# A change to a kernel

A Trainium2 kernel in Tile. Each change is traced through the code before it is run; then its result is given, and at the end why.

## The inputs

From the reference program:

~~~python
D_MODEL = 1024
BATCH = 1
SEQ = 512
DEPTH = 1
N_META = 16
CHUNK = 128
PAD = CHUNK - N_META
RET_HEADS = 4
RET_DK = D_MODEL // RET_HEADS
RET_DV = 2 * RET_DK
SB_HEADS = D_MODEL // 64
SB_DH = 64
D_FF = -(-8 * D_MODEL // (3 * 256)) * 256
ROPE_BASE = 10000.0
NORM_EPS = 1e-6
GN_EPS = 1e-5
PROJ_SPLIT = (
    RET_HEADS * RET_DK,
    RET_HEADS * RET_DK,
    RET_HEADS * RET_DV,
    RET_HEADS * RET_DV,
    SB_HEADS * SB_DH,
    SB_HEADS * SB_DH,
    SB_HEADS * SB_DH,
    D_MODEL,
    D_MODEL,
)
PROJ_WIDTH = sum(PROJ_SPLIT)
kernel_name = "hybrid_retention_stickbreaking_block"
_drawn_inputs = setup_inputs
def setup_inputs(seed: int = 0) -> dict:
    key = jax.random.key(seed)
    ks = jax.random.split(key, 12)
    f32 = jnp.float32
    nrm = lambda k, shape, fan: jax.random.normal(k, shape, f32) * (fan ** -0.5)
    gain = lambda k: 1.0 + 0.02 * jax.random.normal(k, (DEPTH, D_MODEL), f32)
    return {
        "x": jax.random.normal(ks[0], (BATCH, SEQ, D_MODEL), f32),
        "meta_tokens": jax.random.normal(ks[1], (N_META, D_MODEL), f32),
        "w_in": nrm(ks[2], (DEPTH, D_MODEL, PROJ_WIDTH), D_MODEL),
        "w_ret_out": nrm(ks[3], (DEPTH, RET_HEADS * RET_DV, D_MODEL), RET_HEADS * RET_DV),
        "w_sb_out": nrm(ks[4], (DEPTH, SB_HEADS * SB_DH, D_MODEL), SB_HEADS * SB_DH),
        "w_out": nrm(ks[5], (DEPTH, D_MODEL, D_MODEL), D_MODEL),
        "w_ffn_in": nrm(ks[6], (DEPTH, D_MODEL, 2 * D_FF), D_MODEL),
        "w_ffn_out": nrm(ks[7], (DEPTH, D_FF, D_MODEL), D_FF),
        "norm_mix_pre": gain(ks[8]),
        "norm_mix_post": gain(ks[9]),
        "norm_ffn_pre": gain(ks[10]),
        "norm_ffn_post": gain(ks[11]),
    }
def setup_inputs(seed=0):
    import zlib
    import numpy as np
    out = dict(_drawn_inputs(seed))
    spreads = {}
    factors = {'norm_mix_post': 3.466, 'norm_ffn_pre': 3.518, 'norm_ffn_post': 4.904}
    for name, (base, spread) in spreads.items():
        noise = np.random.default_rng([zlib.crc32(name.encode()), seed]).standard_normal(out[name].shape)
        drawn = base * np.exp(spread * noise) if base else spread * noise
        out[name] = __import__('jax').numpy.asarray(drawn.astype(out[name].dtype))
    for name, factor in factors.items():
        out[name] = (out[name] * factor).astype(out[name].dtype)
    return out
~~~

## The kernel

This version passes the check below. Parts that the changes do not touch are left out, as marked.

~~~python
from contextlib import ExitStack
import numpy as np
import concourse.bass as bass
import concourse.tile as tile
from concourse import mybir
from concourse.masks import make_identity
from concourse._compat import with_exitstack
F32 = mybir.dt.float32
F32R = mybir.dt.float32r
AF = mybir.ActivationFunctionType
ALU = mybir.AluOpType
PSUM = bass.MemoryType.PSUM
P = 128
NM = 16
T = 512
L = NM + T
NT = T // P
D = 1024
KD = D // P
RH, DK, DV = 4, 256, 512
# ... lines 21 to 23 left out
O_RQ, O_RK, O_RV, O_RG = 0, 1024, 2048, 4096
O_SQ, O_SK, O_SV, O_GA, O_GB = 6144, 7168, 8192, 9216, 10240
LS = "left"
RS = "right"
# ... lines 28 to 46 left out
):
# ... lines 48 to 54 left out
    ps_a = ps_ac.enter_context(tc.tile_pool(name="ps_a", bufs=2, space=PSUM))
    def bank_p():
        return ps_p.tile([P, 512], F32, tag="p", name="pp")
    def bank_a():
        return ps_a.tile([P, 2, 512], F32, tag="a", name="pa")
# ... lines 60 to 62 left out
    wraw = ctx.enter_context(tc.tile_pool(name="wraw", bufs=2, side=LS, reuse_waits="tile"))
    wun = ctx.enter_context(tc.tile_pool(name="wun", bufs=5, side=LS, reuse_waits="tile"))
# ... lines 65 to 75 left out
    def lo_of(lo, src, hi):
        nc.vector.tensor_tensor(lo, src, hi.bitcast(F32), op=ALU.subtract)
    def split(hi, lo, src):
        nc.scalar.activation(hi, src, AF.Copy)
        lo_of(lo, src, hi)
    def load_units(src, kn, cn, views, wun=wun):
        raw = wraw.tile([P, kn, cn], F32, tag="raw", name="raw")
        nc.sync.dma_start(raw, src.rearrange("(k p) c -> p k c", p=P))
        res = []
        for ks, kl, cs, cl in views:
            wh = wun.tile([P, kl, cl], F32R, tag="wh", name="wh")
            wl = wun.tile([P, kl, cl], F32R, tag="wl", name="wl")
            split(wh, wl, raw[:, ks : ks + kl, cs : cs + cl])
# ... lines 89 to 93 left out
    def feat_mm(dst, unit, xh, xl, kn=KD):
        wh, wl = unit
# ... lines 96 to 99 left out
    def tok_mm(dst, units, xh, xl, first=True, last=True, k0=0):
        n = sum(u[0].shape[1] for u in units)
        i = 0
        for wh, wl in units:
            for kk in range(wh.shape[1]):
                k = k0 + i
                mm(dst, xh(k), wh[:, kk, :], start=(first and i == 0), stop=False)
                mm(dst, xh(k), wl[:, kk, :], start=False, stop=False)
                i += 1
                mm(dst, xl(k), wh[:, kk, :], start=False, stop=(last and i == n))
    def rstd_of(dst, ss, eps, scale, n=P):
        nc.vector.tensor_scalar(dst, ss, scale, eps, op0=ALU.mult, op1=ALU.add)
        nc.gpsimd.tensor_tensor(dst, dst, nhalf[:n], op=ALU.pow)
    H, KH = T // 2, KD // 2
    class Tokens:
        def __init__(self, xT, xL, off, h=H):
            self.xT, self.xL, self.off, self.h, self.sums = xT, xL, off, h, {}
        def quarter(self, i, j):
            k, t = slice(KH * i, KH * (i + 1)), slice(self.off + self.h * j, self.off + self.h * (j + 1))
            return self.xT[:, k, t], self.xL[:, k, t]
        def combine_rows(self, pool, temps):
            th = pool.tile([P, 4, KH, self.h], F32R, name="th", bufs=1)
            tl = pool.tile([P, 4, KH, self.h], F32R, name="tl", bufs=1)
            for n in range(4):
                self.sums[n + 1] = (th[:, n], tl[:, n])
            for k in range(KH):
                t, u = temps()
                b11, b12, b21, b22 = [
                    [v[:, k, :].bitcast(F32) for v in self.quarter(i, j)] for i in range(2) for j in range(2)
                ]
                sub = lambda eng, d, p, q: eng.tensor_tensor(d, p, q, op=ALU.subtract)
                add = lambda eng, d, p, q: eng.tensor_tensor(d, p, q, op=ALU.add)
                t1, t2, t3, t4 = [t[:, n, :] for n in range(4)]
                for eng, d, tmp, p, q in ((nc.vector, t1, u[:, 0, :], b12, b11), (nc.gpsimd, t3, u[:, 1, :], b22, b12)):
                    sub(eng, d, p[0], q[0])
                    sub(eng, tmp, p[1], q[1])
                    add(eng, d, d, tmp)
                for d, p, q in ((t2, b22, t1), (t4, b21, t2)):
                    sub(nc.vector, d, p[0], q)
                    add(nc.vector, d, d, p[1])
                split(th[:, :, k, :], tl[:, :, k, :], t)
        def combine(self, pool, temps):
            f32 = lambda b: (b[0].bitcast(F32), b[1].bitcast(F32))
            b11, b12, b21, b22 = [f32(self.quarter(i, j)) for i in range(2) for j in range(2)]
            t1, t2, t3, t4, u1, u3 = temps
            def differ(eng, dst, p, q, tmp):
                eng.tensor_tensor(dst, p[0], q[0], op=ALU.subtract)
                eng.tensor_tensor(tmp, p[1], q[1], op=ALU.subtract)
                eng.tensor_tensor(dst, dst, tmp, op=ALU.add)
            def less(eng, dst, p, t):
                eng.tensor_tensor(dst, p[0], t, op=ALU.subtract)
                eng.tensor_tensor(dst, dst, p[1], op=ALU.add)
            differ(nc.vector, t1, b12, b11, u1)
            differ(nc.gpsimd, t3, b22, b12, u3)
            less(nc.vector, t2, b22, t1)
            less(nc.vector, t4, b21, t2)
            for n, t in ((2, t2), (3, t3), (1, t1), (4, t4)):
                th = pool.tile([P, KH, H], F32R, name=f"th{n}", bufs=1)
                tl = pool.tile([P, KH, H], F32R, name=f"tl{n}", bufs=1)
                split(th, tl, t)
                self.sums[n] = (th, tl)
        def operand(self, name):
            h, l = self.quarter(int(name[1]) - 1, int(name[2]) - 1) if name[0] == "b" else self.sums[int(name[1])]
            return (lambda k: h[:, k, :]), (lambda k: l[:, k, :])
    PRODUCTS = [("a11", "b11"), ("a12", "b21"), ("s2", "t2"), ("s3", "t3"), ("s1", "t1"), ("s4", "b22"), ("a22", "t4")]
    def wun_split(v, low=None):
        wh = wun.tile([P, v.shape[1], v.shape[2]], F32R, tag="wh", name="wh")
        wl = wun.tile([P, v.shape[1], v.shape[2]], F32R, tag="wl", name="wl")
        nc.scalar.activation(wh, v, AF.Copy)
        (low or nc.vector).tensor_tensor(wl, v, wh.bitcast(F32), op=ALU.subtract)
        return wh, wl
    def feat_quarters(src, sums):
        raw = wraw.tile([P, KD, 2 * P], F32, tag="raw", name="raw")
# ... lines 173 to 178 left out
        nc.gpsimd.tensor_tensor(S1, A21, A22, op=ALU.add)
# ... lines 180 to 182 left out
        f, g = slice(0, KH), slice(KH, KD)
        a, b, c, d = wun_split(raw[:, :, 0:P]), wun_split(x), wun_split(y), wun_split(A22)
        cut = lambda u, k: (u[0][:, k, :], u[1][:, k, :])
        return dict(a11=cut(a, f), a12=cut(a, g), s2=cut(b, f), s3=cut(b, g), s1=cut(c, f), s4=cut(c, g), a22=d)
    def quarters_in_place(*srcs, low=None):
        raw = wraw.tile([P, KD, 2 * P], F32, tag="raw", name="raw")
# ... lines 189 to 194 left out
        nc.gpsimd.tensor_tensor(A22, A21, A22, op=ALU.add)
# ... lines 196 to 199 left out
        f, g = slice(0, KH), slice(KH, KD)
        at = lambda u, k: (u[0][:, k, :], u[1][:, k, :])
        return dict(a11=at(a, f), a12=at(a, g), s2=at(b, f), s4=at(b, g), s3=at(c, f), s1=at(c, g), a22=d)
    def tok_quarters(src, sums=None):
        raws = []
        for i in range(2):
            raw = wraw.tile([P, KH, 512], F32, tag="raw", name="raw")
# ... lines 207 to 213 left out
        if sums is None:
            u["a22"] = wun_split(A22)
            nc.gpsimd.tensor_tensor(A22, A21, A22, op=ALU.add)
# ... lines 217 to 219 left out
            u["s2"], u["s3"], u["s1"], u["s4"] = [wun_split(a) for a in (A11, A21, A22, A12)]
# ... lines 221 to 224 left out
        nc.gpsimd.tensor_tensor(A21, A21, A22, op=ALU.add)
        nc.gpsimd.tensor_tensor(x, A21, A11, op=ALU.subtract)
        nc.gpsimd.tensor_tensor(A12, A12, x, op=ALU.subtract)
        u["s2"], u["s3"], u["s1"] = wun_split(x), wun_split(y), wun_split(A21)
        u["s4"], u["a22"] = wun_split(A12), wun_split(A22)
        return u
    def seven(product, bank1, bank2, ub, after=lambda n: None):
# ... lines 232 to 234 left out
        nc.scalar.activation(ub[:, 1, :], p1, AF.Copy)
# ... lines 236 to 239 left out
        nc.vector.tensor_tensor(ub[:, 0:2, :], p, ub[:, 1:2, :].to_broadcast([P, 2, n]), op=ALU.add)
        p = bank1()
        product(3, p)
        nc.vector.tensor_tensor(ub[:, 2, :], p, ub[:, 1, :], op=ALU.add)
        p = bank1()
        product(4, p)
        nc.vector.tensor_tensor(ub[:, 1:4:2, :], p.rearrange("p (o n) -> p o n", o=1).to_broadcast([P, 2, n]), ub[:, 1:3, :], op=ALU.add)
# ... lines 247 to 250 left out
        nc.vector.tensor_tensor(ub[:, 1:3, :], p, ub[:, 1:3, :], op=ALU.add)
    def feat_seven(u, tok, ub):
# ... lines 253 to 255 left out
        one = iter([bank_p, bank_p, lambda: bank_a()[:, 0, :]])
        seven(product, lambda: next(one)()[:, :H], lambda: bank_b().rearrange("p (a b) -> p a b", a=2), ub)
    def tok_seven(u, tok, ub, **kw):
        def product(n, dst):
# ... lines 260 to 262 left out
            for s in range(2):
                ts_ = slice(s * P, (s + 1) * P)
                tok_mm(dst[:, s * 256 : (s + 1) * 256], [(wh, wl)], lambda k: xh(k)[:, ts_], lambda k: xl(k)[:, ts_])
        one = iter([bank_p, bank_p, bank_b])
        seven(product, lambda: next(one)(), bank_a, ub, **kw)
    hpool = ctx.enter_context(ExitStack())
    hn = hpool.enter_context(tc.tile_pool(name="hn", bufs=1, side=LS, reuse_waits="tile"))
    hT = hn.tile([P, KD, L], F32R, name="hT")
    hL = hn.tile([P, KD, L], F32R, name="hL")
    xm = hn.tile([P, KD, 48], F32R, name="xm")
    def xtok(k):
        return hT[:, k, NM:]
    def ltok(k):
        return hL[:, k, NM:]
# ... lines 277 to 279 left out
        for wh, wl in units:
# ... lines 281 to 286 left out
    mS_d = spill.tile([P, KD, T], F32, name="mS_d")
    gb_d = spill.tile([P, KD, T], F32, name="gb_d")
    ga_d = spill.tile([P, NGE, T], F32, name="ga_d")
    H2 = L // 2
    wide_c = ExitStack()
    wide_p = wide_c.enter_context(tc.tile_pool(name="wide", bufs=1, side=LS, reuse_waits="tile"))
    wide = Tokens(hT, hL, 0, H2)
    s2y = ExitStack()
    ypool = s2y.enter_context(tc.tile_pool(name="ypool", bufs=1, side=RS, reuse_waits="tile"))
    ysb = ypool.tile([P, KD, T], F32, name="ysb")
    class Work:
        def __init__(self):
            self.items, self.cur, self.units = [], None, {}
        def add(self, load, steps, due):
            self.items.append((load, steps, due))
        def step(self):
            while True:
                if self.cur is None:
                    if not self.items:
                        return 0
                    load, steps, self.due = self.items.pop(0)
                    if id(load) not in self.units:
                        self.units[id(load)] = load()
                    self.cur = steps(self.units.pop(id(load)))
# ... lines 311 to 319 left out
    def merge(main, work, cols):
        pieces = list(main)
        total = sum(w for w, _ in pieces)
        owed = 0.0
        for w, fn in pieces:
            fn()
            owed += cols * w / total
            while owed > 0:
                n = work.step()
# ... lines 329 to 331 left out
    def feat_steps(dst, unit, xh, xl, kn=KD):
        wh, wl = unit
        for k in range(kn):
            mm(dst, wh[:, k, :], xh(k), start=(k == 0), stop=False)
            mm(dst, wh[:, k, :], xl(k), start=False, stop=False)
            mm(dst, wl[:, k, :], xh(k), start=False, stop=(k == kn - 1))
            yield 3 * xh(k).shape[-1]
    def tok_steps(dst, units, xh, xl):
        n = sum(u[0].shape[1] for u in units)
        k = 0
        for wh, wl in units:
            for kk in range(wh.shape[1]):
# ... lines 344 to 347 left out
                yield 3 * wh.shape[-1]
    with tc.tile_pool(name="s2", bufs=2, side=RS, reuse_waits="tile") as s2:
        mask = s2.tile([P, L], F32, name="mask", bufs=1)
        nc.gpsimd.memset(mask, 0.0)
        nc.gpsimd.tensor_copy(mask[:, T - P + NM :], ident)
# ... lines 353 to 356 left out
        for i in range(NS):
            t = s2.tile([P, L + 2], F32, name=f"sm{i}", bufs=1)
            nc.gpsimd.memset(t[:, L : L + 2], 0.0)
            sms.append(t)
        for i in range(2):
            am = s2.tile([48, T], F32R, name=f"am{i}", bufs=1)
            nc.gpsimd.memset(am.bitcast(F32), 0.0)
            ams.append(am)
            vm = s2.tile([48, 4, P], F32R, name=f"vm{i}", bufs=1)
# ... lines 366 to 368 left out
        class Values:
            def __init__(self, c):
                self.c = c
            def load(self):
                c = self.c
                src = w_in[:, O_SV + 256 * c : O_SV + 256 * (c + 1)]
                self.vt = vts[c] = s2.tile([P, NT, 4, P], F32R, tag="vt", name="vt")
                self.units = load_units(src, KD, 256, [(0, 4, 0, 256), (4, 4, 0, 256)])
            def part(self, js):
                vt = self.vt
                for j in js:
                    ps = bank_p()[:, :256]
                    t0 = NM + j * P
                    yield from tok_steps(ps, self.units, lambda k: hT[:, k, t0 : t0 + P], lambda k: hL[:, k, t0 : t0 + P])
                    pv = ps.rearrange("p (h d) -> p h d", h=4)
                    split(vt[:, j, :, 0:DH], vt[:, j, :, DH:], pv)
            def tail(self, bank=bank_p):
                ps = bank()[:48, :256]
                k = 0
                for wh, wl in self.units:
                    for kk in range(4):
                        mm(ps, xm[:, k, :], wh[:, kk, :], start=(k == 0), stop=False)
                        mm(ps, xm[:, k, :], wl[:, kk, :], start=False, stop=(k == KD - 1))
                        k += 1
                        yield 2 * 256
                vs = s2.tile([NM, 256], F32, tag="vs", name="vs", bufs=1)
                nc.scalar.activation(vs, ps[32:48], AF.Copy)
                nc.vector.tensor_tensor(vs, ps[0:16], vs, op=ALU.add)
                vv = vs.rearrange("p (h d) -> p h d", h=4)
                vm = vms[self.c % 2]
                split(vm[0:16, :, 0:DH], vm[0:16, :, DH:], vv)
                nc.scalar.activation(vm[32:48, :, :], vm[0:16, :, :].bitcast(F32), AF.Copy)
            def whole(self):
                def steps(_):
                    yield from self.part(range(NT))
                    yield from self.tail()
# ... lines 405 to 471 stand in the diff
            qs, kd, kl = qks[p]
            q, kk = qs[hd], kd[hd]
            hs = slice(0, 64) if hd == 0 else slice(64, 128)
            n = NM + (i + 1) * P
            r0 = L - n
            ts_ = slice(i * P, (i + 1) * P)
            z = bank_a()
            if n > 512:
                for h in range(2):
                    cs = slice(264 * h, 264 * (h + 1))
                    mm(z[:, h, :264], q[:, ts_], kk[:, cs], start=True, stop=False)
                    mm(z[:, h, :264], q[hs, ts_], kl[hs, cs], start=False, stop=True)
                zv = z[:, :, :264]
                o3 = lambda t: t.rearrange("p (a b) -> p a b", a=2)
            else:
                zv = z[:, 0, :n]
                mm(zv, q[:, ts_], kk[:, :n], start=True, stop=False)
                mm(zv, q[hs, ts_], kl[hs, :n], start=False, stop=True)
# ... lines 490 to 492 left out
            nc.scalar.activation(o3(sm[:, r0:L]), zv, AF.Sigmoid, scale=-0.125)
            sp = s2.tile([P, n], F32, tag=f"sp{i}", name="sp", bufs=2)
            nc.scalar.activation(o3(sp), zv, AF.Sigmoid, scale=0.125)
            rev = sm[:, r0:L][:, ::-1]
            nc.vector.tensor_tensor_scan(rev, rev, mask[:, r0:][:, ::-1], 0.0, op0=ALU.mult, op1=ALU.max)
            nc.vector.tensor_tensor(sp, sp, sm[:, r0 + 1 : L + 1], op=ALU.mult)
            return sp
        def turn_meta(hd, att):
            am = ams[hd]
            pt = bank_b()
            for i in range(NT):
                turned(pt[:NM, i * P : (i + 1) * P], att[i][:, 0:NM], ident)
            nc.scalar.activation(am[0:16, :], pt[:NM, :], AF.Copy)
            lo_of(am[32:48, :], pt[:NM, :], am[0:16, :])
        def turn(j, att):
            w = T - j * P
            pt = bank_b()
            for i in range(j, NT):
                turned(pt[:, (i - j) * P : (i - j + 1) * P], att[i][:, NM + j * P : NM + (j + 1) * P], ident)
            ah = s2.tile([P, w], F32R, tag=f"ah{j}", name="ah", bufs=1 + (j > 1))
            al = s2.tile([P, w], F32R, tag=f"al{j}", name="al", bufs=1 + (j > 1))
            split(ah, al, pt[:, :w])
            return ah, al
        def values(p, hd, aT):
            hl = (2 * p + hd) % 4
            vt, vm, am = vts[p // 2], vms[(p // 2) % 2], ams[hd]
            y = bank_b()
            mm(y, vm[:, hl, :], am, start=True, stop=False)
            for n, j in enumerate((3, 2, 1, 0)):
                for t in range(2):
                    mm(y[:, j * P :], vt[:, j, hl, :], aT[j][t], start=False, stop=(n == NT - 1 and t == 1))
            a, b = (slice(0, 64), slice(64, 128)) if hd == 0 else (slice(64, 128), slice(0, 64))
            nc.scalar.activation(ysb[a, p, :], y[b], AF.Copy)
            nc.vector.tensor_tensor(ysb[a, p, :], y[a], ysb[a, p, :], op=ALU.add)
# ... lines 527 to 540 left out
                (1.0, z, 0, 3), (1.0, z, 0, 2), (0.8, z, 0, 1), (0.8, z, 0, 0),
                (1.0, z, 1, 3), (0.5, t, 0, 3), (0.5, t, 0, 2), (1.0, z, 1, 2), (1.0, t, 0, 1), (0.8, z, 1, 1),
                (1.2, tm, 0, 0), (1.2, t, 0, 0), (1.4, z, 1, 0), (0.8, pv, 0, 0),
                (0.5, t, 1, 3), (0.7, t, 1, 2), (1.0, t, 1, 1), (1.2, tm, 1, 0), (1.6, t, 1, 0), (0.5, pv, 1, 0),
            ]
            head = [(3.0, nop, 0, 0)] if p == 0 else []
            return [(w, lambda fn=fn, hd=hd, i=i: fn(hd, i)) for w, fn, hd, i in head + seq]
        NPAIR = SH // 2
        grow = s2.tile([KD, P], F32, name="grow", bufs=1)
        gcol = s2.tile([P, KD], F32, name="gcol", bufs=1)
        xts = [ysb[:, 2 * i : 2 * i + 2, :].rearrange("p a b -> p (a b)") for i in range(NT)]
        xts.append(xts[0])
        gps = bank_a()
        def xload(i):
            if i == NT:
                nc.sync.dma_start(xts[i][:NM], meta)
            else:
                nc.sync.dma_start(xts[i], x[i * P : (i + 1) * P, :])
        def innorm(i):
# ... lines 560 to 566 stand in the diff
            for j in range(2):
                hx = s2.tile([P, 512], F32, tag=("qa", "qb")[j], name="hx")
                cs = slice(512 * j, 512 * (j + 1))
                nc.vector.scalar_tensor_tensor(hx[:n], xt[:n, cs], ss[:n], gps[:n, j, :], op0=ALU.mult, op1=ALU.mult)
                pt = bank_b().rearrange("p (a b) -> p a b", a=4)
                for a in range(4):
                    turned(pt[:, a, :n], hx[:n, a * P : (a + 1) * P], ident[:n, :n])
                ks = slice(4 * j, 4 * j + 4)
                split(hT[:, ks, c0 : c0 + n], hL[:, ks, c0 : c0 + n], pt[:, :, :n])
        nc.sync.dma_start(grow, g_mix_pre.rearrange("o (k p) -> (o k) p", p=P))
        xload(0)
        pg = bank_b()
        turned(pg[:, :KD], grow, ident[:KD, :KD])
        nc.scalar.activation(gcol, pg[:, :KD], AF.Copy)
        for k in range(KD):
            turned(gps[:, k // 4, (k % 4) * P : (k % 4 + 1) * P], gcol[:, k : k + 1].to_broadcast([P, P]), ident)
        vals = [Values(0), Values(1)]
        innorm(0)
        vals[0].load()
        xload(1)
        vals[1].load()
        innorm(1)
        for i in range(2, NT + 1):
            xload(i)
        work = Work()
        qk_work(work, 0)
        for j in range(NT):
            for v in vals:
                for _ in v.part((j,)):
                    pass
            if j + 2 <= NT:
                innorm(j + 2)
        nc.vector.memset(xm[:, :, 16:32].bitcast(F32), 0.0)
# ... lines 600 to 606 stand in the diff
                pass
        work.settle(-1)
        pinned[0] = True
        QUEUE = ["q1", "b0", "q2", "b2", "q3", "v2", "q4", "b4", "q5", "v3", "q6", "b6", "q7", "a0", "a2"]
        COLS = [43000] * 8
        for i, e in enumerate(QUEUE):
            n = int(e[1])
            if e[0] == "q":
                qk_work(work, n)
            elif e[0] == "v":
                work.add(*Values(n).whole(), 2 * n - 1)
            else:
                gate_work(work, *((O_GB, n, gb_d) if e[0] == "b" else (O_GA, n, ga_d)), NPAIR)
        for p in range(NPAIR):
            merge(pair(p), work, COLS[p])
            work.settle(p)
        work.settle(NPAIR)
    pinned[0] = False
# ... lines 625 to 627 left out
    tokens = Tokens(hT, hL, NM)
    with tc.tile_pool(name="s3", bufs=2, side=RS, reuse_waits="tile") as s3:
        heads = Tokens(None, None, 0)
        q_of = lambda i, j: ysb[:, KH * i : KH * (i + 1), H * j : H * (j + 1)]
        own = {}
        for i, j in ((0, 0), (1, 0), (1, 1)):
            own[i, j] = [s3.tile([P, KH, H], F32R, name=f"y{n}{i}{j}", bufs=1) for n in "hl"]
        heads.quarter = lambda i, j: own[i, j]
        split(*own[0, 0], q_of(0, 0))
        split(*own[1, 0], q_of(1, 0))
        th, tl = [s3.tile([P, 4, KH, H], F32R, name=n, bufs=1) for n in ("yth", "ytl")]
        for n in range(4):
            heads.sums[n + 1] = (th[:, n], tl[:, n])
        sub = lambda eng, d, p, q: eng.tensor_tensor(d, p, q, op=ALU.subtract)
        for k in range(KH):
            t = s3.tile([P, 4, H], F32, tag="t", name="t")
            b11, b12, b21, b22 = [q_of(i, j)[:, k, :] for i in range(2) for j in range(2)]
            t1, t2, t3, t4 = [t[:, n, :] for n in range(4)]
            sub(nc.vector, t1, b12, b11)
            sub(nc.gpsimd, t3, b22, b12)
            sub(nc.vector, t2, b22, t1)
            sub(nc.vector, t4, b21, t2)
            split(th[:, :, k, :], tl[:, :, k, :], t)
        split(*own[1, 1], q_of(1, 1))
        def temps():
            return s3.tile([P, 4, H], F32, tag="t", name="t"), s3.tile([P, 2, H], F32, tag="u", name="u")
        for f in range(0, KD, 2):
            u = quarters_in_place(w_sb_out[:, P * f : P * (f + 2)], low=nc.gpsimd)
            gb = s3.tile([P, 2, T], F32, tag="gb", name="gb")
            nc.sync.dma_start(gb, gb_d[:, f : f + 2, :])
            ub = s3.tile([P, 2, T], F32, tag="ub", name="ub")
            feat_seven(u, heads, ub.rearrange("p f (t n) -> p (f t) n", t=2))
            nc.vector.tensor_tensor(ub, ub, gb, op=ALU.mult)
            nc.sync.dma_start(mS_d[:, f : f + 2, :], ub)
            if f == 0:
                tokens.combine_rows(tpool, temps)
    s2y.close()
    s4c = ExitStack()
    RT = 3
    s4 = s4c.enter_context(tc.tile_pool(name="s4", bufs=2, side=RS, reuse_waits="tile"))
    s4.tile([P, L], F32R, tag="qk", name="qk", bufs=8)
    cosT = s4.tile([P, L], F32, name="cosT", bufs=1)
    sinT = s4.tile([P, L], F32, name="sinT", bufs=1)
    nc.scalar.dma_start(cosT, rot[0])
    nc.scalar.dma_start(sinT, rot[1])
    xm2 = s4.tile([P, KH, 48], F32R, name="xm2", bufs=1)
    nc.vector.memset(xm2[:, :, 16:32].bitcast(F32), 0.0)
    rvm = s4.tile([80, DV], F32R, name="rvm", bufs=1)
    nc.vector.memset(rvm.bitcast(F32), 0.0)
    smt = s4.tile([80, T], F32R, name="smt", bufs=1)
    nc.vector.memset(smt.bitcast(F32), 0.0)
    for j in range(NT):
        for n in ("sh", "sl"):
            s4.tile([P, T - j * P], F32R, tag=f"{n}{j}", name=n, bufs=1)
    s4.tile([P, L], F32, tag="dec", name="dec", bufs=1)
    s4.tile([P, 4, 512], F32, tag="ub", name="ub", bufs=1)
    s4.tile([P, NT, DV], F32, tag="g", name="g", bufs=1)
    acc = s4.tile([P, KD, T], F32, name="acc", bufs=1)
# ... lines 686 to 688 left out
    xd = s4.tile([P, L], F32, tag="rt", name="xd", bufs=RT)[:, : 2 * KH * NM].rearrange("p (a b c) -> p a b c", a=2, b=KH)
    for i, t in enumerate((hT, hL)):
        nc.vector.tensor_tensor(xd[:, i], t[:, KH:KD, 0:NM].bitcast(F32), t[:, 0:KH, 0:NM].bitcast(F32), op=ALU.subtract)
    nc.vector.tensor_tensor(xd[:, 0], xd[:, 0], xd[:, 1], op=ALU.add)
    split(xm2[:, :, 0:16], xm2[:, :, 32:48], xd[:, 0])
    def tok_units(src, wun=wun):
        us = []
        kt = src.shape[0] // P
        for k in range(0, kt, 4):
            kn = min(4, kt - k)
            us += load_units(src[k * P : (k + kn) * P, :], kn, 512, [(q, 2, 0, 512) for q in range(0, kn, 2)], wun)
        return us
    def rv_proj(h):
        u = tok_quarters(w_in[:, O_RV + DV * h : O_RV + DV * (h + 1)], s4 if h else None)
        ub = s4.tile([P, 4, 512], F32, tag="ub", name="ub", bufs=1)
        vs = s4.tile([P, L], F32, tag="rt", name="vs", bufs=RT)[:NM, :DV]
        def meta_part(n):
            c = 0 if n == 1 else 1
            ps, cs = bank_b()[:48, :256], slice(256 * c, 256 * (c + 1))
# ... lines 708 to 712 left out
            nc.scalar.activation(vs[:, cs], ps[32:48], AF.Copy)
            nc.vector.tensor_tensor(vs[:, cs], ps[0:16], vs[:, cs], op=ALU.add)
        tok_seven(u, tokens, ub, after=meta_part)
        vh = s4.tile([P, NT, DV], F32R, tag="vh", name="vh", bufs=1)
        vl = s4.tile([P, NT, DV], F32R, tag="vl", name="vl", bufs=1)
        for q in range(4):
            c, t = q // 2, q % 2
            dst = lambda v: v[:, 2 * t : 2 * t + 2, 256 * c : 256 * (c + 1)]
            split(dst(vh), dst(vl), ub[:, q, :].rearrange("p (a b) -> p a b", a=2))
        split(rvm[0:16, :], rvm[64:80, :], vs)
        nc.scalar.activation(rvm[32:48, :], rvm[0:16, :].bitcast(F32), AF.Copy)
        return [(vh[:, j, :], vl[:, j, :]) for j in range(NT)]
    def rotate(x1, x2, c, s, shp, hl):
        def tmp():
            t = s4.tile([P, L], F32, tag="rt", name="rt", bufs=RT)
            return shp(t)
        t1, t2 = tmp(), tmp()
        nc.vector.tensor_tensor(t1, x1, c, op=ALU.mult)
        nc.vector.tensor_tensor(t2, x2, s, op=ALU.mult)
        nc.vector.tensor_tensor(t1, t1, t2, op=ALU.subtract)
        split(*hl[0], t1)
        t3, t4 = tmp(), tmp()
        nc.vector.tensor_tensor(t3, x1, s, op=ALU.mult)
        nc.vector.tensor_tensor(t4, x2, c, op=ALU.mult)
        nc.vector.tensor_tensor(t3, t3, t4, op=ALU.add)
        split(*hl[1], t3)
    def qk_tile():
        return s4.tile([P, L], F32R, tag="qk", name="qk", bufs=8)
    def ret_qk(h):
        uq = feat_quarters(w_in[:, O_RQ + DK * h : O_RQ + DK * (h + 1)], s4)
        pq = s4.tile([P, 4, H], F32, tag="ub", name="pq", bufs=1)
        feat_seven(uq, tokens, pq)
        pq = pq.rearrange("p (a b) c -> p a (b c)", a=2)
        q = [(qk_tile(), qk_tile()) for _ in range(2)]
        idf = lambda t: t[:, :T]
        rotate(pq[:, 0, :], pq[:, 1, :], cosT[:, NM:], sinT[:, NM:], idf, [(a[:, :T], b[:, :T]) for a, b in q])
        uk = feat_units(w_in[:, O_RK + DK * h : O_RK + DK * (h + 1)])
        pks = []
        for e in range(2):
            pk = bank_a()
            for i in range(2):
                cs = slice(264 * i, 264 * (i + 1))
                feat_mm(pk[:, i, :264], uk[e], lambda k: hT[:, k, cs], lambda k: hL[:, k, cs])
            pks.append(pk[:, :, :264])
        k = [(qk_tile(), qk_tile()) for _ in range(2)]
        two = lambda t: t.rearrange("p (a b) -> p a b", a=2)
        rotate(pks[0], pks[1], two(cosT), two(sinT), two, [(two(a), two(b)) for a, b in k])
        return q, k
    def ret_scores(h, q, k):
        st = []
        dec = s4.tile([P, L], F32, tag="dec", name="dec", bufs=1)
# ... lines 764 to 766 left out
        for e in range(2):
            for a, b in ((0, 0), (0, 1), (1, 0)):
                mm(pb[:NM], k[e][a][:, 0:NM], q[e][b][:, :T], start=(n == 0), stop=(n == 5))
                n += 1
        tm = s4.tile([P, T], F32, tag="rt", name="tm", bufs=RT)
        nc.vector.tensor_tensor(tm[:NM], pb[:NM], dec[0:NM, NM:], op=ALU.mult)
        split(smt[0:16, :], smt[32:48, :], tm[:NM])
        nc.scalar.activation(smt[64:80, :], smt[0:16, :].bitcast(F32), AF.Copy)
        for j in range(NT):
            w = T - j * P
            pb = bank_b()
            n = 0
            for e in range(2):
                for a, b in ((0, 0), (0, 1), (1, 0)):
                    mm(pb[:, :w], k[e][a][:, NM + j * P : NM + (j + 1) * P], q[e][b][:, j * P : T], start=(n == 0), stop=(n == 5))
                    n += 1
            tm = s4.tile([P, T], F32, tag="rt", name="tm", bufs=RT)
# ... lines 784 to 786 left out
            split(sh, sl, tm[:, :w])
            st.append((sh, sl))
        return st
    def ret_pv(h, st, vts, us, gts):
        for i in range(NT):
            y = bank_b()
            mm(y, smt[:, i * P : (i + 1) * P], rvm, start=True, stop=False)
            for j in range(i + 1):
                cs = slice((i - j) * P, (i - j + 1) * P)
# ... lines 796 to 810 left out
        ub = s4.tile([P, 4, 512], F32, tag="ub", name="ub", bufs=1)
# ... lines 812 to 818 left out
    def ret_T(gts):
        yT = []
        for e in range(4):
# ... lines 822 to 825 left out
            split(a[:, :T], b[:, :T], pt)
            yT.append((a[:, :T], b[:, :T]))
        return yT
    def ret_out(h, yT, done):
        for c in range(2):
            src = w_ret_out[DV * h : DV * (h + 1), 512 * c : 512 * (c + 1)]
            us = load_units(src, 4, 512, [(0, 4, 0, 256), (0, 4, 256, 256)])
            for f in range(4 * c, 4 * c + 4):
                wh, wl = us[(f % 4) // 2]
                fs = slice((f % 2) * P, (f % 2 + 1) * P)
                ps = bank_p()
                feat_mm(ps, (wh[:, :, fs], wl[:, :, fs]), lambda k: yT[k][0], lambda k: yT[k][1], 4)
                done(f, ps)
    def first(f, ps):
        nc.scalar.activation(acc[:, f, :], ps, AF.Copy)
    def add(f, ps):
        nc.vector.tensor_tensor(acc[:, f, :], ps, acc[:, f, :], op=ALU.add)
    vts = rv_proj(0)
    for h in range(RH):
        q, k = ret_qk(h)
        us = tok_quarters(w_in[:, O_RG + DV * h : O_RG + DV * (h + 1)], s4)
        st = ret_scores(h, q, k)
        gts = ret_gate(us)
        ret_pv(h, st, vts, us, gts)
        yT = ret_T(gts)
        if h + 1 < RH:
            vts = rv_proj(h + 1)
            ret_out(h, yT, first if h == 0 else add)
        else:
            gall = [s4.tile([P, 4, T], F32, tag=t, name="ga", bufs=1) for t in ("vh", "vl")]
            ga = [gall[f // 4][:, f % 4, :] for f in range(KD)]
            base = []
            for f in range(0, KD, 2):
                mb = s4.tile([P, 2, T], F32, tag="st", name="mb")
                nc.sync.dma_start(mb, mS_d[:, f : f + 2, :])
                base += [mb[:, 0, :], mb[:, 1, :]]
                def gate(f):
                    nc.vector.tensor_tensor(acc[:, f, :], acc[:, f, :], ga[f], op=ALU.mult)
                    nc.vector.tensor_tensor(acc[:, f, :], acc[:, f, :], base[f], op=ALU.add)
                if f < NGE:
                    nc.sync.dma_start(gall[f // 4][:, f % 4 : f % 4 + 2, :], ga_d[:, f : f + 2, :])
                else:
                    u = quarters_in_place(w_in[:, O_GA + P * f : O_GA + P * (f + 2)])
                    ub = s4.tile([P, 4, H], F32, tag="ub", name="ub", bufs=1)
                    feat_seven(u, tokens, ub)
                    nc.scalar.activation(gall[f // 4][:, f % 4 : f % 4 + 2, :].rearrange("p f (t n) -> p (f t) n", t=2), ub, AF.Sigmoid)
                gate(f), gate(f + 1)
            def merge(f, ps):
                t = s4.tile([P, L], F32, tag="rt", name="mg", bufs=RT)[:, :T]
                nc.vector.tensor_tensor(t, ps, ga[f], op=ALU.mult)
                nc.vector.tensor_tensor(t, t, acc[:, f, :], op=ALU.add)
                split(hT[:, f, NM:], hL[:, f, NM:], t)
# ... lines 878 to 881 left out
    h2 = s6.tile([P, NT, D], F32, name="h2")
# ... lines 883 to 885 left out
    nT = n2.tile([P, KD, T], F32R, name="nT")
    nL = n2.tile([P, KD, T], F32R, name="nL")
    with tc.tile_pool(name="s6w", bufs=4, side=RS, reuse_waits="tile") as s6w, tc.tile_pool(
        name="s6t", bufs=2, side=RS, reuse_waits="tile"
    ) as s6t:
        gpost = s6t.tile([P, D], F32, name="gpost", bufs=1)
        gffn = s6t.tile([P, D], F32, name="gffn", bufs=1)
        us = [tok_units(w_out[:, 0:512]), tok_units(w_out[:, 512:1024], wun=s6w)]
        nc.sync.dma_start(gpost, g_mix_post.to_broadcast([P, D]))
        for i in range(NT):
            nc.sync.dma_start(h2[:, i, :], x[i * P : (i + 1) * P, :])
        nc.sync.dma_start(gffn, g_ffn_pre.to_broadcast([P, D]))
# ... lines 898 to 900 left out
        def out_half(i, c):
            t0 = NM + i * P
            if c == 0:
                st[i] = (s6t.tile([P, D], F32, tag="mix", name="mix", bufs=3), [col("sc0"), col("sc1")])
            mix, sc = st[i]
            cs = slice(512 * c, 512 * (c + 1))
            ps = bank_b() if i < 2 and c == 0 else bank_p()
            tok_mm(ps, us[c], lambda k: hT[:, k, t0 : t0 + P], lambda k: hL[:, k, t0 : t0 + P])
# ... lines 909 to 911 left out
        def norms(i):
            mix, sc = st[i]
            ss, rs, r2 = col("ss"), col("rs"), col("r2")
            nc.vector.tensor_tensor(ss, sc[0], sc[1], op=ALU.add)
            rstd_of(rs, ss, 1e-6, 1.0 / D)
            sq2 = [col("s20"), col("s21")]
            for c in range(2):
                cs = slice(512 * c, 512 * (c + 1))
                nc.vector.scalar_tensor_tensor(h2[:, i, cs], mix[:, cs], rs, h2[:, i, cs], op0=ALU.mult, op1=ALU.add)
# ... lines 921 to 923 left out
            nc.vector.tensor_tensor(s2_, sq2[0], sq2[1], op=ALU.add)
            rstd_of(r2, s2_, 1e-6, 1.0 / D)
            for c in range(2):
                cs = slice(512 * c, 512 * (c + 1))
                nc.vector.scalar_tensor_tensor(mix[:, cs], h2[:, i, cs], r2, gffn[:, cs], op0=ALU.mult, op1=ALU.mult)
        def turn2(i):
            mix, _ = st[i]
            for j in range(2):
# ... lines 932 to 935 left out
                ks = slice(4 * j, 4 * j + 4)
                split(nT[:, ks, i * P : (i + 1) * P], nL[:, ks, i * P : (i + 1) * P], pt)
# ... lines 938 to 946 left out
        early = [bank_a() for _ in range(2)]
# ... lines 948 to 950 left out
        for cs in (slice(0, H), slice(H, T)):
# ... lines 952 to 956 left out
    gt = gp.tile([P, NPF, 4, H], F32, name="gt")
    tqa = gp.tile([P, NTA, 3, H], F32, name="tqa")
    t23 = {k: tqa[:, k, 0:2] for k in range(NTA)}
    t4s = {k: tqa[:, k, 2:3] for k in range(NTA)}
    def gate_sums(k, eng=nc.gpsimd):
        b11, b12, b21, b22 = [gt[:, k, i, :] for i in range(4)]
        t2, t3, t4 = t23[k][:, 0, :], t23[k][:, 1, :], t4s[k][:, 0, :]
        sub = lambda d, p, q: keep2(eng.tensor_tensor(d, p, q, op=ALU.subtract))
        sub(t3, b22, b12)
        sub(b12, b12, b11)
        sub(t2, b22, b12)
        sub(t4, b21, t2)
# ... lines 969 to 971 left out
    with tc.tile_pool(name="s7", bufs=2, side=RS, reuse_waits="tile") as s7:
        for f2 in range(NF // 2):
            if f2 == 0:
                for e in range(2):
                    f = 2 * f2 + e
                    ps = early[f]
                    s = s7.tile([P, T], F32, tag="ub", name="s")
# ... lines 979 to 983 left out
            qa, qb = [s7.tile([P, 4, H], F32, tag="ub", name="ub") for _ in range(2)]
            feat_seven(ua, ntok, qa)
            nc.scalar.activation(qa, qa, AF.Silu)
            feat_seven(ub_, ntok, qb)
            nc.vector.tensor_tensor(gt[:, f2], qb, qa, op=ALU.mult)
# ... lines 989 to 991 left out
    g0p = ctx.enter_context(tc.tile_pool(name="g0p", bufs=2, side=RS, reuse_waits="tile"))
    g0 = [g0p.tile([P, 4, H], F32R, tag="x", name=n) for n in ("gh0", "gl0")]
# ... lines 994 to 1000 left out
    with tc.tile_pool(name="s8", bufs=2, side=RS, reuse_waits="tile") as s8:
        gfin = s8.tile([P, D], F32, name="gfin", bufs=1)
        nc.scalar.dma_start(gfin, g_ffn_post.to_broadcast([P, D]))
        fo = s8.tile([P, NT, D], F32, name="fo", bufs=1)
        tq4 = s8.tile([P, NPF - NTA, 1, H], F32, name="tq4", bufs=1)
        pass_a, pass_b = ExitStack(), ExitStack()
        ta = pass_a.enter_context(tc.tile_pool(name="ta", bufs=1, side=RS, reuse_waits="tile"))
        tq23 = ta.tile([P, NPF - NTA, 2, H], F32, name="tq23")
# ... lines 1009 to 1012 left out
        part = [[] for _ in range(NT)]
        def square(i, cs):
            sc = col(f"s{len(part[i])}")
            part[i].append(sc)
            sq = s8.tile([P, 512], F32, tag="sq", name="sq", bufs=1)
            nc.scalar.activation(sq[:, : cs.stop - cs.start], fo[:, i, cs], AF.Square, accum_out=sc)
        def gained(i, cs, eng=nc.gpsimd):
            keep(eng.tensor_tensor(fo[:, i, cs], fo[:, i, cs], gfin[:, cs], op=ALU.mult))
        def rms(i):
            ss, rs = part[i][0], col("rs")
            for o in part[i][1:]:
                keep(nc.vector.tensor_tensor(ss, ss, o, op=ALU.add))
            keep(nc.vector.tensor_scalar(rs, ss, 1.0 / D, 1e-6, op0=ALU.mult, op1=ALU.add))
            keep2(nc.gpsimd.tensor_tensor(rs, rs, nhalf, op=ALU.pow))
            return rs
        def fin(i, rs, cols=(0, 1)):
            for c in cols:
                cs = slice(512 * c, 512 * (c + 1))
                keep(nc.vector.scalar_tensor_tensor(fo[:, i, cs], fo[:, i, cs], rs, h2[:, i, cs], op0=ALU.mult, op1=ALU.add))
                nc.sync.dma_start(out[i * P : (i + 1) * P, cs], fo[:, i, cs])
        raws, gs, ws = {}, {}, {}
        def gate_split(k, b):
            parts = (((gt[:, k, 0:2], (0, 4)), (t23[k], (2, 3))), ((gt[:, k, 2:4], (1, 5)), (t4s[k], (6,))))
            if b == 1 and k in LATE:
                r = late22[k]
                gs[k, 5] = r[:, 0, :], r[:, 1, :]
                split(*gs[k, 5], gt[:, k, 3])
                parts = None, ((gt[:, k, 2:3], (1,)), (t4s[k], (6,)))
            for i, (src, ms) in enumerate(parts[b]):
# ... lines 1042 to 1045 left out
                else:
                    gh = pool.tile([P, 2, H], F32R, tag="gh", name="gh", bufs=2)
                    gl = pool.tile([P, 2, H], F32R, tag="gl", name="gl", bufs=2)
                split(gh[:, :n], gl[:, :n], src)
                for j, m in enumerate(ms):
                    gs[k, m] = gh[:, j, :], gl[:, j, :]
        def last_sums(k):
            a11, s3, a12, a22 = [raws[k][:, i, :] for i in range(4)]
            keep2(nc.gpsimd.tensor_tensor(s3, a22, s3, op=ALU.subtract))
            keep2(nc.gpsimd.tensor_tensor(a11, a12, s3, op=ALU.subtract))
        def weights(k, b):
# ... lines 1057 to 1060 left out
                    raw = wraw.tile([P, 4, 512], F32, tag="raw", name="raw")
# ... lines 1062 to 1071 left out
            tt = lambda d, p, q, op: keep2(nc.gpsimd.tensor_tensor(d, p, q, op=op))
            vv = lambda d, p, q, op: nc.vector.tensor_tensor(d, p, q, op=op)
            if b == 0:
                x = g0p.tile([P, 2, 512], F32, tag="x", name="x") if kept else raw[:, 2:4, :]
                s1, s2 = x[:, 0, :], x[:, 1, :]
                tt(s1, a21, a22, ALU.add)
                vv(a21, a11, a21, ALU.subtract)
                (tt if k in POOLS else vv)(s2, a22, a21, ALU.subtract)
                u, v = wun_split(raw[:, 0:2, :]), wun_split(x)
                ws.setdefault(k, {}).update({0: at(u, 0), 3: at(u, 1), 4: at(v, 0), 2: at(v, 1)})
            else:
# ... lines 1083 to 1086 left out
                if k in LATE[1:]:
                    r = late4[k]
                    v = r[:, 0:1, :], r[:, 1:2, :]
                    split(*v, raw[:, 0:1, :])
# ... lines 1091 to 1093 left out
        def product(n, k, start, stop, ss=(0, 1)):
            (xh, xl), (wh, wl) = gs[k, n], ws[k][n]
            for s in ss:
                ts_ = slice(s * P, (s + 1) * P)
                for dst, cs in ps[n][s]:
                    mm(dst, xh[:, ts_], wh[:, cs], start=start, stop=False)
                    mm(dst, xh[:, ts_], wl[:, cs], start=False, stop=False)
# ... lines 1101 to 1106 left out
        for b in range(2):
            if b == 1:
# ... lines 1109 to 1113 left out
                for i in (1, 3):
                    two = g0p.tile([P, 2, 2, H], F32R, tag="x", name="late")
# ... lines 1116 to 1146 left out
            plus = lambda d, p, o: keep(nc.vector.tensor_tensor(d, p, o, op=ALU.add))
# ... lines 1148 to 1230 left out
~~~

## The check

Each version is built for the chip and then run in the instruction-level simulator with its race detector on. The run must end, and the outputs must be finite and agree with the reference within bounds. A version can fail by a data race, a semaphore race, a deadlock, NaN or inf, wrong values, a read of memory that it has not written, or a refusal by the build. The simulator fills memory that was never written with NaN and refuses most reads of bytes that still belong to an earlier tile. Tile gives a tile its slot at its first write; tiles of one tag take their slots in the order in which the code first writes them, while other ready work may be reordered; a deadlock over slots is found when the kernel is built.

## Change 1, to the kernel above

~~~diff
--- before.py
+++ after.py
@@ -405,67 +405,80 @@
                 return self.load, steps
         qks = {}
         flat = lambda t: t.rearrange("p a b -> p (a b)")
-        def wide_seven(u, ub):
+        def wide_seven(u, done):
+            x = {}
             def product(n):
                 a, b = PRODUCTS[n]
                 ps = bank_p()[:, :H2]
                 yield from feat_steps(ps, u[a], *wide.operand(b), KH)
-                plus = lambda d, p, o: nc.vector.tensor_tensor(d, p, o, op=ALU.add)
+                plus = lambda d, o: nc.vector.tensor_tensor(x[d], ps, x[o], op=ALU.add)
+                if n in (0, 1, 3, 4):
+                    x[(1, 0, 0, 2, 3)[n]] = wide_tile()
                 if n == 0:
-                    nc.scalar.activation(ub[:, 1, :], ps, AF.Copy)
+                    nc.scalar.activation(x[1], ps, AF.Copy)
                 elif n == 4:
-                    plus(ub[:, 1:4:2, :], ps.rearrange("p (o n) -> p o n", o=1).to_broadcast([P, 2, H2]), ub[:, 1:3, :])
+                    plus(3, 2)
+                    plus(1, 1)
                 else:
-                    d, o = {1: (0, 1), 2: (1, 1), 3: (2, 1), 5: (1, 1), 6: (2, 2)}[n]
-                    plus(ub[:, d, :], ps, ub[:, o, :])
+                    plus(*{1: (0, 1), 2: (1, 1), 3: (2, 1), 5: (1, 1), 6: (2, 2)}[n])
+                if n in (1, 4, 5, 6):
+                    q = {1: 0, 4: 3, 5: 1, 6: 2}[n]
+                    done(q // 2, q % 2, x[q])
             for n in range(7):
                 yield from product(n)
         def wide_tile():
-            return s2.tile([P, 4, H2], F32, tag="ub", name="ub", bufs=1)
+            return s2.tile([P, H2], F32, tag="ub", name="ub", bufs=5)
+        PLAIN = 1
         def qk_work(work, p):
             def plain_load():
                 return [feat_units(w_in[:, o + P * p : o + P * (p + 1)])[0] for o in (O_SQ, O_SK)]
             def plain(us):
-                ub = wide_tile()
-                for i, t0, n in ((0, NM, T), (1, 0, H2), (1, H2, H2)):
-                    ps = bank_p()[:, :n]
-                    ts_ = slice(t0, t0 + n)
-                    yield from feat_steps(ps, us[i], lambda k: hT[:, k, ts_], lambda k: hL[:, k, ts_])
-                    nc.scalar.activation(ub[:, 2 * i : 2 * i + 2, :].rearrange("p a b -> p (a b)")[:, ts_], ps, AF.Copy)
-                parts(ub)
+                for i in range(2):
+                    for t in range(2):
+                        ps = bank_p()[:, :H2]
+                        ts_ = slice(H2 * t, H2 * (t + 1))
+                        yield from feat_steps(ps, us[i], lambda k: hT[:, k, ts_], lambda k: hL[:, k, ts_])
+                        part(i, t, ps)
             def load():
                 cols = [w_in[:, o + P * p : o + P * (p + 1)] for o in (O_SQ, O_SK)]
                 return quarters_in_place(*cols, low=nc.gpsimd)
             def steps(u):
-                ub = wide_tile()
-                yield from wide_seven(u, ub)
-                parts(ub)
-            def parts(ub):
-                pq, pk = [ub[:, 2 * i : 2 * i + 2, :].rearrange("p a b -> p (a b)") for i in range(2)]
-                pq = pq[:, NM:]
-                qa, qb = [s2.tile([P, T], F32R, tag=n, name=n) for n in ("qa", "qb")]
-                ka, kb, kl = [s2.tile([P, L], F32R, tag=n, name=n) for n in ("ka", "kb", "kl")]
-                nc.scalar.activation(qa[0:64], pq[0:64], AF.Copy)
-                nc.scalar.activation(ka[0:64], pk[0:64], AF.Copy)
-                nc.scalar.activation(ka[64:128], pk[0:64], AF.Copy)
-                nc.scalar.activation(kb[64:128], pk[64:128], AF.Copy)
-                nc.scalar.activation(kb[0:64], pk[64:128], AF.Copy)
-                nc.scalar.activation(qb[64:128], pq[64:128], AF.Copy)
-                lo_of(qa[64:128], pq[0:64], qa[0:64])
-                lo_of(kl[0:64], pk[0:64], ka[0:64])
-                lo_of(kl[64:128], pk[64:128], kb[64:128])
-                lo_of(qb[0:64], pq[64:128], qb[64:128])
-                qks[p] = [(qa, qb), (ka, kb), kl]
-            work.add(*((load, steps) if p else (plain_load, plain)), p - 1)
+                yield from wide_seven(u, part)
+            got = {}
+            def tiles(i):
+                if i not in got:
+                    n, m = (("qa", "qb"), T) if i == 0 else (("ka", "kb", "kl"), L)
+                    got[i] = [s2.tile([P, m], F32R, tag=a, name=a) for a in n]
+                    if len(got) == 2:
+                        qks[p] = [got[0], got[1][:2], got[1][2]]
+                return got[i]
+            def part(i, t, x):
+                a, b = slice(0, 64), slice(64, 128)
+                if i == 0:
+                    qa, qb = [v[:, H2 * t - NM * (t > 0) : H2 * (t + 1) - NM] for v in tiles(0)]
+                    v = x[:, NM * (t == 0) :]
+                    nc.scalar.activation(qa[a], v[a], AF.Copy)
+                    nc.scalar.activation(qb[b], v[b], AF.Copy)
+                    lo_of(qa[b], v[a], qa[a])
+                    lo_of(qb[a], v[b], qb[b])
+                else:
+                    ka, kb, kl = [v[:, H2 * t : H2 * (t + 1)] for v in tiles(1)]
+                    nc.scalar.activation(ka[a], x[a], AF.Copy)
+                    nc.scalar.activation(ka[b], x[a], AF.Copy)
+                    nc.scalar.activation(kb[b], x[b], AF.Copy)
+                    nc.scalar.activation(kb[a], x[b], AF.Copy)
+                    lo_of(kl[a], x[a], ka[a])
+                    lo_of(kl[b], x[b], kb[b])
+            work.add(*((load, steps) if p > PLAIN else (plain_load, plain)), p - 1)
         def gate_work(work, off, f, dst, due):
             def load():
                 return quarters_in_place(w_in[:, off + P * f : off + P * (f + 2)], low=nc.gpsimd)
+            def done(e, t, x):
+                v = x[:, NM * (t == 0) :]
+                nc.scalar.activation(v, v, AF.Sigmoid)
+                nc.sync.dma_start(dst[:, f + e, H2 * t - NM * (t > 0) : H2 * (t + 1) - NM], v)
             def steps(u):
-                ub = wide_tile()
-                yield from wide_seven(u, ub)
-                v = ub.rearrange("p (f a) b -> p f (a b)", f=2)[:, :, NM:]
-                nc.scalar.activation(v, v, AF.Sigmoid)
-                nc.sync.dma_start(dst[:, f : f + 2, :], v)
+                yield from wide_seven(u, done)
             work.add(load, steps, due)
         cnt = [0]
         def score(p, hd, i):
@@ -560,7 +573,7 @@
             n = NM if i == NT else P
             c0 = 0 if i == NT else NM + i * P
             xt = xts[i]
-            junk = wide_tile().rearrange("p a b -> p (a b)")[:, :D]
+            junk = bank_a().rearrange("p a b -> p (a b)")
             ss = cst.tile([P, 1], F32, name=f"ss{i}")
             nc.scalar.activation(junk[:n], xt[:n], AF.Square, accum_out=ss[:n])
             rstd_of(ss[:n], ss[:n], 1e-6, 1.0 / D, n)
@@ -600,7 +613,8 @@
         nc.vector.tensor_copy(xm[:, :, 0:16], hT[:, :, 0:NM].bitcast(F32))
         nc.vector.tensor_copy(xm[:, :, 32:48], hL[:, :, 0:NM].bitcast(F32))
         def temps():
-            return wide_tile(), s2.tile([P, L], F32, tag="sp3", name="tu", bufs=2).rearrange("p (a b) -> p a b", a=2)
+            t = s2.tile([P, 4 * H2], F32, tag="vt", name="tt", bufs=2)
+            return t.rearrange("p (a b) -> p a b", a=4), s2.tile([P, L], F32, tag="sp3", name="tu", bufs=2).rearrange("p (a b) -> p a b", a=2)
         wide.combine_rows(wide_p, temps)
         for v in vals:
             for _ in v.tail(bank_b):
~~~

### Trace

1. The diff, hunk by hunk.
   - `wide_seven(u, done)`: the single `[P, 4, H2]` tile of tag "ub" becomes separate `[P, H2]` tiles in dict `x`. Each finished quarter goes to `done`.
   - `wide_tile`: tag "ub" goes from 1 slot of 4224 B to 5 slots of 1056 B.
   - `PLAIN = 1`: pairs 0 and 1 now take the plain path. `plain` makes four `bank_p` groups of 264 columns and passes PSUM straight to `part`.
   - `tiles` and `part` replace `parts`: "qa", "qb", "ka", "kb", "kl" are filled by halves.
   - `gate_work`: sigmoid and DMA per quarter.
   - `innorm`: `junk` moves to `bank_a()` (PSUM tag "a", 2 slots).
   - `temps`: the first temporary moves from "ub" to tag "vt", `[P, 4 * H2]`, `bufs=2`. The second stays on "sp3", `bufs=2`.

2. `wide_seven`, by hand.
   - n=0: x[1]=p0. n=1: x[0]=p1+x[1], done(0,0). n=2: x[1]+=p2. n=3: x[2]=p3+x[1].
   - n=4: `plus(3, 2)` gives x[3]=p4+x[2], then `plus(1, 1)` gives x[1]+=p4, and done(1,1) gets x[3].
   - n=5: x[1]+=p5, done(0,1). n=6: x[2]+=p6, done(1,0).
   - Does splitting the n=4 broadcast change a value? The old line wrote ub[1]=p+ub[1] and ub[3]=p+ub[2]; the new pair computes the same.
   - Is a quarter altered after `done`? x[0] is last used at n=1, x[3] is written only at n=4, x[1] ends at n=5 and x[2] at n=6. The values hold, and the in-place sigmoid spoils no later operand.
   - Four tiles per unit are live against five slots, and none waits on a later unit's tile.

3. Indices in `part`. For i=0, t=0: q columns 0:248, v = x[:, 16:264], 248 wide. For t=1: 264-16=248 to 528-16=512, 264 wide, v whole. For i=1: k columns 0:264 and 264:528. All 512 and 528 columns are covered. `lo_of` on the plain path has one PSUM input (`v[a]`) and one SBUF input (`qa[a]`), within the limit of one PSUM tensor input that the Trainium skill's page "PSUM — Partial Sum Buffer" gives for VectorE. `qks[p]` is set when the second of `tiles(0)`, `tiles(1)` is made, inside the same unit. The DMA columns in `gate_work` follow the same arithmetic. Closed.

4. `junk` in PSUM. `gps = bank_a()` is written by the `turned` calls before `innorm(0)` and read through `innorm(4)`, so it holds one of the two "a" slots. Each `junk` takes the other and is never read, so it is released after its Square. Its flat view is 1024 fp32, written by ScalarE in a 4-byte dtype. No cycle arises here.

5. "ub" grows from 4224 B to 5280 B, 1056 B per partition. The new "vt" user is smaller than the existing tile: `[P, NT, 4, P]` is 4·4·128·4 = 8192 B, against 4·264·4 = 4224 B. The whole sum cannot be formed from the printed lines, and the growth is small.

6. Slots of tag "vt". `s2` has `bufs=2` and `Values.load` gives no other count, so there are two. Order of first writes in the code:
   - `vals = [Values(0), Values(1)]`, and both `load()` calls make vts[0] and vts[1].
   - The loop `for j in range(NT): for v in vals: for _ in v.part((j,))` writes both at j=0 through `split(vt[:, j, :, 0:DH], ...)`. Both slots are now held.
   - Only after that loop comes `wide.combine_rows(wide_p, temps)`, whose `t, u = temps()` runs KH = 4 times. Its first t is the third "vt" tile.

   Which slot can it get? vts[0] is released after its last reader. The readers are in `values`: `vt, vm, am = vts[p // 2], ...` and `mm(y[:, j * P :], vt[:, j, hl, :], aT[j][t], ...)`, for p = 0 and 1. vts[1] waits for p = 2 and 3. So the first t of the combine needs `values` of pairs 0 and 1 to have run.

7. Could pairs 0 and 1 run before the combine? `PLAIN = 1` makes both pairs' q and k come from the plain path, which reads hT and hL, not the combined sums. From q and k alone, pair 0 looks free to go first. Its remaining slots decide.

8. Tag "sp3". The combine's u is `s2.tile([P, L], F32, tag="sp3", ..., bufs=2)`. In `score`, `sp = s2.tile([P, n], F32, tag=f"sp{i}", ..., bufs=2)` with i=3 is the same tag, n = 16+512 = 528. First writes in code order: u(k=0), u(k=1), u(k=2), u(k=3), then sp of pair 0, head 0, i=3.
   - u(0) and u(1) can take both slots, since `sub(eng, tmp, p[1], q[1])` reads only hT and hL. Their release needs `add(d, d, tmp)`, where d is a slice of t.
   - t(0) has no slot until vts[0] or vts[1] is released (step 6), so that add cannot run and u(0) and u(1) stay held.
   - u(2) therefore gets no slot, and sp3 of pair 0 comes behind u(2) and u(3) in the order of its tag.

9. Closing the chain for pair 0, head 0. `values(p, hd, aT)` loops over `(3, 2, 1, 0)` and reads `aT[3]`. `turn(j, att)` loops `for i in range(j, NT)`, so `turn(3, ...)` reads `att[3]`, the output of `score(0, 0, 3)`, the "sp3" tile. The cycle is:
   - t(0) waits for vts[0] to be released;
   - vts[0] waits for the `values` matmuls of pairs 0 and 1;
   - those wait for the sp3 tile of score i=3;
   - that tile waits behind u(2) and u(3), hence for u(0) to be released;
   - u(0) waits for `add(d, d, tmp)` into t(0).

   Can reordering of ready work break it? No: "vt" and "sp3" tiles are first written in code order, and each remaining link is a data dependence or a slot release. Taking vts[1]'s slot instead fails too, as that needs pairs 2 and 3.

10. Would the old version have met it? There t had its own tag "ub", which `wide_tile` served in turn, so t(0) got a slot without any `values` call, and u followed. The move to "vt" alone ties the combine to the attention values.

11. A second link points the same way. "b0" follows "q1" in QUEUE, and its `wide.operand(b)` reads sums that the combine never produces. q1 costs 4·8·3·264 = 25344 of pair 0's 43000 columns, so b0's matmuls start inside pair 0. What `pinned[0] = True` does to matmul order stands in omitted lines; the verdict does not need it.

12. Weighing. Arithmetic, halves, PSUM operands and "ub" slots close. The fault is the circular slot wait over "vt" and "sp3". It is certain on every schedule and is met while slots are assigned, before any value is computed. Forecast: the build finds a deadlock.

Verdict before the run: it deadlocks (chance of passing: 3 in 100).

### Result

The version deadlocked.

~~~text
DeadlockException: Deadlock detected!
Tile tt_496 (needed by I-501, InstTensorTensor from kernel.py::130) is waiting for a slot of tag 'vt' of pool 's2' (bufs=2); all of that tag's slots are held by vt_157, vt_169.
Tile tu_525 (needed by I-530, InstTensorTensor from kernel.py::130) is waiting for a slot of tag 'sp3' of pool 's2' (bufs=2); all of that tag's slots are held by tu_497, tu_511.
Tile pa_867 (needed by I-868, InstMatmult from kernel.py::73) is waiting for a slot of tag 'a' of pool 'ps_a' (bufs=2); all of that tag's slots are held by pa_794, pa_848.
Tile wh_994 (needed by I-996, InstActivation from kernel.py::168) is waiting for a slot of tag 'wh' (without tag= or offset=, a tile's tag is its name) of pool 'wun' (bufs=5); all of that tag's slots are held by wh_743, wh_749, wh_753, wh_761, wh_765.
Tile raw_1449 (needed by I-1450, InstDMACopy from kernel.py::191) is waiting for a slot of tag 'raw' (without tag= or offset=, a tile's tag is its name) of pool 'wraw' (bufs=2); all of that tag's slots are held by raw_1212, raw_991.
If the tiles on a line above must be live at the same time, raise bufs= for their tag or give some of them another tag.
  line 1241, in kernel: with _tile.TileContext(nc, schedule_with_timeline_sim=True) as tc:
~~~

## Trying a fix

Steps 6 to 9 found this fault: tt_496 is the combine's first t, barred by vt_157 and vt_169; tu_525 is u(2), barred by tu_497 and tu_511. The temporary needs storage no later pair must release; `ysb` is idle between `innorm` and `values`.

~~~diff
--- before.py
+++ after.py
@@ -613,6 +613,8 @@
         nc.vector.tensor_copy(xm[:, :, 0:16], hT[:, :, 0:NM].bitcast(F32))
         nc.vector.tensor_copy(xm[:, :, 32:48], hL[:, :, 0:NM].bitcast(F32))
+        spare = iter((1984, 3040, 1984, 3040))
         def temps():
-            t = s2.tile([P, 4 * H2], F32, tag="vt", name="tt", bufs=2)
+            c = next(spare)
+            t = flat(ysb)[:, c : c + 4 * H2]
             return t.rearrange("p (a b) -> p a b", a=4), s2.tile([P, L], F32, tag="sp3", name="tu", bufs=2).rearrange("p (a b) -> p a b", a=2)
         wide.combine_rows(wide_p, temps)
~~~

The four calls alternate over columns 1984:3040 and 3040:4096 of `ysb`, whose 8·512 = 4096 columns are already allocated. Earlier readers are the `innorm` calls; later writers are `values` of pairs 3 to 7, so the dependences run forward and u is released. Remaining risks are the unchanged 1056 B growth of "ub", left-out lines that may use `ysb`, and a second slot wait behind the first. A pass is likely. Chance of passing: 80 in 100.

The patched version passed the check.

The run confirms the cause: with `t` in `flat(ysb)`, the build completes and the check passes; nothing was run on a chip. The patch cures the fault for the check. It gives up only the "vt" placement of the first temporary, whose two places in `ysb` are used in turn. The forecast allowed for left-out lines that may use `ysb`; the run met no fault there. No other place to mend shows in the printed code.

## Why change 1 failed

The deciding rule, first writes of one tag in code order, is stated by the check; the order itself comes from the code, where both `Values` and the combine's temporaries are written before any `score`. Before the change the first temporary came from `wide_tile()`, whose slot was freed by work that needs no attention value. So each u could be released inside the combine, and sharing "sp3" with `score` did no harm.

On a chip. The build stops while the instructions are being ordered, so no program exists and nothing reaches a chip.

The trace in hindsight. Steps 6, 8 and 9 decided it. Step 10 errs in "t had its own tag": the old `temps` returned `wide_tile()`, so tag "ub" was shared with the work units and `junk`; its conclusion stands. Step 11 was left aside over omitted lines; in the patched version the combine completes, so that link is gone. The patched version passes and leaves u on "sp3", which supports the reading that the move to "vt" alone set the fault off. It also keeps the PSUM `junk`, the half-tile `part` and the five "ub" slots, which agrees with steps 3, 4 and 5.

To carry over. When a temporary moves to another tag, list which tiles already hold that tag's slots and what their last readers wait for, then check whether anything those readers wait for, a value or a slot of any tag, can come only after the temporary has been written.
